# A change to a kernel

A Trainium2 kernel in Tile. Each change is traced through the code before it is run; then its result is given, and at the end why.

## The inputs

From the reference program:

~~~python
D_MODEL = 2048
BATCH = 1
SEQ = 256
DEPTH = 1
MEM_TOKENS = 256
HEAD_DIM = 64
N_Q_HEADS = 16
N_KV_HEADS = 4
Q_PER_KV = N_Q_HEADS // N_KV_HEADS
ATTN_WIDTH = N_Q_HEADS * HEAD_DIM
KV_WIDTH = N_KV_HEADS * HEAD_DIM
WINDOW = 128
BLOCK = 128
ROPE_THETA = 10000.0
CONV_WIDTH = 1024
CONV_K = 3
X_HEADS = 4
X_HEAD_DIM = 128
X_WIDTH = X_HEADS * X_HEAD_DIM
FFN_HIDDEN = -(-(8 * D_MODEL) // (3 * 256)) * 256
EPS = 1e-6
IN_SIZES = (ATTN_WIDTH, KV_WIDTH, KV_WIDTH, CONV_WIDTH, CONV_WIDTH, CONV_WIDTH, D_MODEL, D_MODEL)
IN_WIDTH = ATTN_WIDTH + 2 * KV_WIDTH + 3 * CONV_WIDTH + 2 * D_MODEL
kernel_name = "hybrid_gated_swa_shortconv_xattn_block"
_drawn_inputs = setup_inputs
def setup_inputs(seed: int = 0) -> dict:
    key = jax.random.key(seed)
    ks = jax.random.split(key, 20)
    f32 = jnp.float32
    def w(k, shape, fan_in):
        return jax.random.normal(k, shape, f32) * (fan_in ** -0.5)
    def gain(k, shape):
        return 1.0 + 0.01 * jax.random.normal(k, shape, f32)
    return {
        "x": jax.random.normal(ks[0], (BATCH, SEQ, D_MODEL), f32),
        "mem": jax.random.normal(ks[1], (BATCH, MEM_TOKENS, D_MODEL), f32),
        "g_mix": gain(ks[2], (DEPTH, D_MODEL)),
        "w_in": w(ks[3], (DEPTH, D_MODEL, IN_WIDTH), D_MODEL),
        "conv_w": w(ks[4], (DEPTH, CONV_K, CONV_WIDTH), CONV_K),
        "attn_sinks": 0.5 * jax.random.normal(ks[5], (DEPTH, N_Q_HEADS), f32),
        "w_attn_proj": w(ks[6], (DEPTH, ATTN_WIDTH, D_MODEL), ATTN_WIDTH),
        "w_conv_proj": w(ks[7], (DEPTH, CONV_WIDTH, D_MODEL), CONV_WIDTH),
        "w_mix_out": w(ks[8], (DEPTH, D_MODEL, D_MODEL), D_MODEL),
        "g_xattn": gain(ks[9], (DEPTH, D_MODEL)),
        "g_mem": gain(ks[10], (DEPTH, D_MODEL)),
        "w_xq": w(ks[11], (DEPTH, D_MODEL, X_WIDTH), D_MODEL),
        "w_xkv": w(ks[12], (DEPTH, D_MODEL, 2 * X_WIDTH), D_MODEL),
        "w_xo": w(ks[13], (DEPTH, X_WIDTH, D_MODEL), X_WIDTH),
        "g_ffn": gain(ks[14], (DEPTH, D_MODEL)),
        "w_ffn_in": w(ks[15], (DEPTH, D_MODEL, 2 * FFN_HIDDEN), D_MODEL),
        "w_ffn_out": w(ks[16], (DEPTH, FFN_HIDDEN, D_MODEL), FFN_HIDDEN),
        "g_final": gain(ks[17], (D_MODEL,)),
    }
def setup_inputs(seed=0):
    import zlib
    import numpy as np
    out = dict(_drawn_inputs(seed))
    spreads = {}
    factors = {'g_mix': 5.835,
     'attn_sinks': 200.0,
     'g_xattn': 64.0,
     'g_mem': 64.0,
     'g_ffn': 200.0,
     'g_final': 179.84}
    for name, (base, spread) in spreads.items():
        noise = np.random.default_rng([zlib.crc32(name.encode()), seed]).standard_normal(out[name].shape)
        drawn = base * np.exp(spread * noise) if base else spread * noise
        out[name] = __import__('jax').numpy.asarray(drawn.astype(out[name].dtype))
    for name, factor in factors.items():
        out[name] = (out[name] * factor).astype(out[name].dtype)
    return out
~~~

## The kernel

This version passes the check below.

~~~python
from contextlib import ExitStack, nullcontext
import numpy as np
import concourse.bass as bass
import concourse.tile as tile
from concourse import mybir
from concourse.masks import make_identity
from concourse._compat import with_exitstack
F32 = mybir.dt.float32
F32R = mybir.dt.float32r
AF = mybir.ActivationFunctionType
ALU = mybir.AluOpType
AX = mybir.AxisListType
PSUM = bass.MemoryType.PSUM
P = 128
D = 2048
T = 256
NT = T // P
KD = D // P
HD = 64
NH = 16
NKV = 4
AW = NH * HD
KVW = NKV * HD
CW = 1024
KC = CW // P
XH = 4
XHD = 128
XW = XH * XHD
FF = 5632
KF = FF // P
EPS = 1e-6
C = 512
NK = 2
NEG = -3.0e38
@with_exitstack
def hybrid_block(ctx, tc, a, out):
    nc = tc.nc
    const = ctx.enter_context(tc.tile_pool(name="const", bufs=1))
    xp = ctx.enter_context(tc.tile_pool(name="xp", bufs=1))
    wp = ctx.enter_context(tc.tile_pool(name="wp", bufs=2))
    sp = ctx.enter_context(tc.tile_pool(name="sp", bufs=3))
    tiny = ctx.enter_context(tc.tile_pool(name="tiny", bufs=4))
    acc = ctx.enter_context(tc.tile_pool(name="acc", bufs=5, space=PSUM))
    tps = ctx.enter_context(tc.tile_pool(name="tps", bufs=3, space=PSUM))
    def split(hi, lo, src):
        nc.scalar.copy(hi, src)
        nc.vector.tensor_tensor(out=lo, in0=src, in1=hi.bitcast(F32), op=ALU.subtract)
    def rows_kp(W):
        v = W.rearrange("(k p) n -> p k n", p=P)
        return lambda k0, n: v[:, k0:k0 + n, :]
    def rows_pk(W, m):
        v = W.rearrange("(c p k) n -> c p k n", p=P, k=m)
        return lambda k0, n: v[k0 // m][:, k0 % m:k0 % m + n, :]
    pending = []
    def weights(W, kt, c0, cols, hooks, lead=0):
        tiles = list(range(lead)) + list(range(lead, kt, NK))
        for i, k0 in enumerate(tiles):
            for f in (hooks or {}).get(k0, ()):
                f()
            if i:
                for _ in range(-(-len(pending) // min(len(tiles) - i, C // P))):
                    next(pending.pop(0), None)
            n = 1 if k0 < lead else min(NK, kt - k0)
            raw = wp.tile([P, NK, C], F32, tag="raw", name="raw", bufs=5)
            nc.sync.dma_start(raw[:, :n, :cols], W(k0, n)[:, :, c0:c0 + cols])
            hi = wp.tile([P, NK, C], F32R, tag="whi", name="whi", bufs=3)
            lo = wp.tile([P, NK, C], F32R, tag="wlo", name="wlo", bufs=3)
            split(hi[:, :n, :cols], lo[:, :n, :cols], raw[:, :n, :cols])
            yield k0, n, hi, lo
    def gemm_ft(W, kt, X, c0, evac, cols=C, hooks=None):
        nm = cols // P
        ps = [acc.tile([P, C], F32, tag="acc", name="acc") for _ in range(nm)]
        for k0, n, hi, lo in weights(W, kt, c0, cols, hooks):
            for m in range(nm):
                ms = slice(m * P, (m + 1) * P)
                for k in range(n):
                    kk = k0 + k
                    nc.tensor.matmul(
                        ps[m], lhsT=hi[:, k, ms], rhs=X[:, kk].rearrange("p s t -> p (s t)"),
                        start=(kk == 0), stop=False,
                    )
                    nc.tensor.matmul(
                        ps[m][:, :T], lhsT=lo[:, k, ms], rhs=X[:, kk, 0, :],
                        start=False, stop=(kk == kt - 1),
                    )
        steps = []
        for m in range(nm):
            t2 = sp.tile([P, T], F32, tag="half", name="half")
            nc.scalar.copy(t2, ps[m][:, T:])
            steps.append(evac(m, ps[m][:, :T], t2))
            next(steps[-1])
        pending.extend(steps)
    def gemm_tf(W, kt, X, c0, evac, cols=C, hooks=None, last=1, lead=0, head=1):
        ps = [acc.tile([P, C], F32, tag="acc", name="acc") for _ in range(NT)]
        def part(t, k0, n, hi, lo):
            tsl = slice(t * P, (t + 1) * P)
            o = ps[t][:, :cols]
            for k in range(n):
                kk = k0 + k
                xh, xl = X[:, kk, 0, tsl], X[:, kk, 1, tsl]
                nc.tensor.matmul(o, lhsT=xh, rhs=hi[:, k, :cols], start=(kk == 0), stop=False)
                nc.tensor.matmul(o, lhsT=xh, rhs=lo[:, k, :cols], start=False, stop=False)
                nc.tensor.matmul(o, lhsT=xl, rhs=hi[:, k, :cols], start=False, stop=(kk == kt - 1))
        held = []
        for i, wt in enumerate(weights(W, kt, c0, cols, hooks, lead)):
            held.append(wt)
            if i + 1 < head or kt - NK * last < wt[0] + wt[1] < kt:
                continue
            end = held[-1][0] + held[-1][1] == kt
            with tc.manual_schedule(engines={mybir.EngineType.PE}) if end and last > 1 else nullcontext():
                for t in range(NT):
                    for w in held:
                        part(t, *w)
                    if end:
                        evac(t, ps[t][:, :cols])
            held = []
    def add(out_, p0, p1):
        nc.vector.tensor_tensor(out=out_, in0=p0, in1=p1, op=ALU.add)
    ident = const.tile([P, P], F32, name="ident")
    make_identity(nc, ident)
    warm = const.tile([P, 1], F32, name="warm")
    nc.gpsimd.memset(warm, 0.0)
    nc.scalar.activation(warm, warm, AF.Square)
    mhalf = const.tile([P, NT], F32, name="mhalf")
    nc.gpsimd.memset(mhalf, -0.5)
    ones = const.tile([P, P], F32, name="ones")
    nc.gpsimd.memset(ones, 1.0)
    def gain(n, m):
        o = const.tile([P, KD], F32, name=n)
        if m == KD:
            nc.sync.dma_start(o, a[n][0].rearrange("(p k) -> p k", k=m))
        else:
            nc.sync.dma_start(o.rearrange("p (c k) -> p c k", k=m), a[n][0].rearrange("(c p k) -> p c k", p=P, k=m))
        return o
    g_mix = gain("g_mix", KD)
    heat = tps.tile([P, C], F32, tag="tp", name="heat")
    for i in range(32):
        nc.tensor.matmul(heat[:, :P], lhsT=ident, rhs=ident, start=True, stop=True)
    mask = const.tile([P, 2, P], F32, name="mask")
    nc.gpsimd.memset(mask, 0.0)
    nc.gpsimd.affine_select(
        out=mask[:, 1, :], in_=mask[:, 1, :], compare_op=ALU.is_ge, fill=NEG,
        base=0, pattern=[[-1, P]], channel_multiplier=1,
    )
    nc.gpsimd.affine_select(
        out=mask[:, 0, :], in_=mask[:, 0, :], compare_op=ALU.is_gt, fill=NEG,
        base=0, pattern=[[1, P]], channel_multiplier=-1,
    )
    def sumsq(src, ss):
        junk = sp.tile([P, C], F32, tag="junk", name="junk", bufs=1)
        nc.scalar.activation(junk, src, AF.Square, accum_out=ss)
    def rstd_sum(ss):
        s1 = tiny.tile([P, NT], F32, tag="s1sum", name="s1sum")
        nc.vector.tensor_reduce(s1, ss, axis=AX.X, op=ALU.add)
        return rstd_from(s1)
    def rstd_from(ss):
        n = ss.shape[1]
        ms = tiny.tile([P, n], F32, tag=f"ms{n}", name="ms")
        nc.vector.tensor_scalar(ms, ss, 1.0 / D, EPS, op0=ALU.mult, op1=ALU.add)
        r = tiny.tile([P, n], F32, tag=f"rstd{n}", name="rstd")
        nc.gpsimd.tensor_tensor(out=r, in0=ms, in1=mhalf[:, :n], op=ALU.pow)
        return r
    Q = 32
    NJ = T // Q
    sel = const.tile([P, Q], F32, name="sel")
    nc.gpsimd.tensor_tensor(out=sel, in0=ident[:, 0:Q], in1=ident[:, Q:2 * Q], op=ALU.add)
    for i in (2, 3):
        nc.gpsimd.tensor_tensor(out=sel, in0=sel, in1=ident[:, i * Q:(i + 1) * Q], op=ALU.add)
    def feat(stage, m, k0, n, kx, g, X, j0=0, nj=NJ):
        nt = nj * Q
        xt = sp.tile([P, n, nt], F32, tag="xt", name="xt", bufs=2)
        v = stage.rearrange("p j (a k) -> p k j a", k=m)
        for k in range(n):
            nc.vector.transpose(xt[:, k, :].rearrange("p (j b) -> p j b", b=Q), v[:, k0 + k, j0:j0 + nj, :])
        high_low([xt[:, k, :] for k in range(n)], kx, g, X, slice(j0 * Q, j0 * Q + nt))
    def high_low(srcs, kx, g, X, tsl=slice(0, T)):
        for k, src in enumerate(srcs):
            gk = g[:, kx + k:kx + k + 1]
            xh, xl = X[:, kx + k, 0, tsl], X[:, kx + k, 1, tsl]
            nc.scalar.activation(xh, src, AF.Copy, scale=gk)
            nc.vector.scalar_tensor_tensor(
                out=xl, in0=src, scalar=gk, in1=xh.bitcast(F32), op0=ALU.mult, op1=ALU.subtract)
    def stage_in(stage, src, i, j0=0, nj=NJ, eng=nc.sync):
        v = src.rearrange("(j b) (i f) -> i b j f", b=Q, i=P // Q)
        eng.dma_start(stage[Q * i:Q * (i + 1), j0:j0 + nj, :], v[i][:, j0:j0 + nj, :])
    def stage_rms(stage, name):
        ss = tiny.tile([P, NJ], F32, tag="ssj", name="ssj")
        for j in range(NJ):
            sumsq(stage[:, j, :], ss[:, j:j + 1])
        z = sp.tile([P, NJ, Q], F32, tag="rw", name="z", bufs=2)
        nc.vector.tensor_tensor(
            out=z, in0=ss.unsqueeze(2).broadcast_to([P, NJ, Q]), in1=sel.unsqueeze(1).broadcast_to([P, NJ, Q]),
            op=ALU.mult)
        ps = tps.tile([P, T], F32, tag="tp", name="ssp")
        nc.tensor.matmul(ps, lhsT=ones, rhs=z.rearrange("p j b -> p (j b)"), start=True, stop=True)
        w = sp.tile([P, NT, P], F32, tag="rw", name="w", bufs=2)
        nc.vector.tensor_tensor(
            out=w, in0=ps.rearrange("p (t n) -> p t n", n=P), in1=ident.unsqueeze(1).broadcast_to([P, NT, P]),
            op=ALU.mult)
        s1 = tiny.tile([P, NT], F32, tag="s1sum", name="s1sum")
        nc.vector.tensor_reduce(s1, w, axis=AX.X, op=ALU.add)
        r = rstd_from(s1)
        return r, spread(r, name)
    def bounce(c, st, eng=nc.sync):
        hd = dp.tile([T, C], F32, tag="hd", name="hd")
        eng.dma_start(hd.rearrange("(t p) f -> p t f", p=P), h[:, :, c * C:(c + 1) * C])
        for i in range(P // Q):
            stage_in(st, hd, i, eng=eng)
    def spread(r, name):
        rB = const.tile([P, T], F32, tag="rB", name=name, bufs=2)
        tp = tps.tile([P, T], F32, tag="tp", name="tp")
        for t in range(NT):
            w = sp.tile([P, P], F32, tag="rw", name="rw", bufs=2)
            nc.vector.tensor_scalar(w, ones, r[:, t:t + 1], None, op0=ALU.mult)
            nc.tensor.transpose(tp[:, t * P:(t + 1) * P], w, ident)
        nc.vector.tensor_copy(rB, tp)
        return rB
    def scale(o, rB):
        nc.vector.tensor_tensor(out=o, in0=o, in1=rB, op=ALU.mult)
    with ExitStack() as ph:
        mp = ph.enter_context(tc.tile_pool(name="mp", bufs=1))
        ap_ = ph.enter_context(tc.tile_pool(name="ap", bufs=2))
        W = rows_pk(a["w_in"][0], KD)
        x0 = mp.tile([P, NJ, C], F32, tag="x0", name="x0")
        X1 = xp.tile([P, KD, 2, T], F32R, tag="X", name="X1")
        HJ = NJ // 2
        def x_in(th):
            for i in range(P // Q):
                stage_in(x0, a["x"][0], i, th * HJ, HJ)
        def x_feat(k0, th):
            feat(x0, KD, k0, 2, k0, g_mix, X1, th * HJ, HJ)
        first = {0: [lambda: x_in(0), lambda: x_feat(0, 0)],
                 2: [lambda: x_in(1), lambda: x_feat(2, 0), lambda: x_feat(0, 1), lambda: x_feat(2, 1)]}
        for k in range(4, KD, 2):
            first[k] = [lambda k=k: feat(x0, KD, k, 2, k, g_mix, X1)]
        q_sb = mp.tile([P, NT, AW], F32, tag="sc", name="q_sb")
        k_sb = mp.tile([P, NT, KVW], F32, tag="k_sb", name="k_sb")
        v_sb = mp.tile([P, NT, KVW], F32, tag="v_sb", name="v_sb")
        def evac_q(c):
            def evac(t, p):
                if not r0:
                    r0.extend(stage_rms(x0, "r0B"))
                nc.scalar.activation(q_sb[:, t, c * C:(c + 1) * C], p, AF.Copy, scale=r0[0][:, t:t + 1])
            return evac
        r0 = []
        gemm_tf(W, KD, X1, 0, evac_q(0), hooks=first, lead=2, head=3)
        NR = 3 * KC
        rows = const.tile([NR, P], F32, name="rows")
        nc.sync.dma_start(rows, a["conv_w"][0].rearrange("j (r c) -> (j r) c", c=P))
        cols_ps = tps.tile([P, C], F32, tag="tp", name="cols_ps")
        nc.tensor.transpose(cols_ps[:, :NR], rows, ident[:NR, :NR])
        colv = const.tile([P, NR], F32, name="colv")
        nc.vector.tensor_copy(colv, cols_ps[:, :NR])
        rope = const.tile([P, NT, 2, HD // 2], F32, name="rope")
        nc.sync.dma_start(rope, a["rope_table"].rearrange("(t p) s d -> p t s d", p=P))
        sink = const.tile([P, NH], F32, name="sink")
        nc.sync.dma_start(sink, a["attn_sinks"].broadcast_to([P, NH]))
        g_x, g_mem, g_ffn = gain("g_xattn", C // P), gain("g_mem", KD), gain("g_ffn", C // P)
        gemm_tf(W, KD, X1, C, evac_q(1))
        def evac_kv(t, p):
            nc.scalar.activation(k_sb[:, t, :], p[:, :KVW], AF.Copy, scale=r0[0][:, t:t + 1])
            nc.scalar.activation(v_sb[:, t, :], p[:, KVW:], AF.Copy, scale=r0[0][:, t:t + 1])
        gemm_tf(W, KD, X1, AW, evac_kv)
        sa = mp.tile([P, KD, T], F32, tag="sa", name="sa")
        def rotary(s_sb, nh):
            for t in range(NT):
              for h0 in range(0, nh, 8):
                n8 = min(8, nh - h0)
                v = s_sb[:, t, h0 * HD:(h0 + n8) * HD].rearrange("p (h s d) -> p h s d", s=2, d=HD // 2)
                x1, x2 = v[:, :, 0, :], v[:, :, 1, :]
                cs = rope[:, t:t + 1, 0, :].broadcast_to([P, n8, HD // 2])
                sn = rope[:, t:t + 1, 1, :].broadcast_to([P, n8, HD // 2])
                tm = [sa[:, i, :].rearrange("p (h d) -> p h d", d=HD // 2)[:, :n8, :] for i in range(4)]
                tt = nc.gpsimd.tensor_tensor
                tt(out=tm[0], in0=x1, in1=cs, op=ALU.mult)
                tt(out=tm[1], in0=x2, in1=sn, op=ALU.mult)
                tt(out=tm[2], in0=x2, in1=cs, op=ALU.mult)
                tt(out=tm[3], in0=x1, in1=sn, op=ALU.mult)
                tt(out=x1, in0=tm[0], in1=tm[1], op=ALU.subtract)
                tt(out=x2, in0=tm[2], in1=tm[3], op=ALU.add)
        rotary(k_sb, NKV)
        rotary(q_sb, NH)
        yc = mp.tile([P, KC, 2, T], F32R, tag="yc", name="yc")
        for c in range(CW // C):
            zts = []
            def evac_z(m, p0, p1, zts=zts):
                if not zts:
                    zts.append(mp.tile([P, C // P, T], F32, tag="zt", name="zt"))
                zt = zts[0]
                add(zt[:, m, :], p0, p1)
                yield
                scale(zt[:, m, :], r0[1])
                scale(zt[:, m, :], r0[1])
            gemm_ft(W, KD, X1, AW + 2 * KVW + c * C, evac_z)
            def evac_c(m, p0, p1, c=c, zts=zts):
                zt = zts[0]
                cz = mp.tile([P, T + 2], F32, tag="cz", name="cz", bufs=4)
                nc.vector.memset(cz[:, 0:2], 0.0)
                add(cz[:, 2:], p0, p1)
                yield
                nc.vector.tensor_tensor(out=cz[:, 2:], in0=cz[:, 2:], in1=zt[:, m, :], op=ALU.mult)
                mm = c * (C // P) + m
                w = [colv[:, j * KC + mm:j * KC + mm + 1] for j in range(3)]
                y = zt[:, m, :]
                nc.vector.tensor_scalar(y, cz[:, 0:T], w[0], None, op0=ALU.mult)
                for j in (1, 2):
                    nc.vector.scalar_tensor_tensor(
                        out=y, in0=cz[:, j:j + T], scalar=w[j], in1=y, op0=ALU.mult, op1=ALU.add)
            gemm_ft(W, KD, X1, AW + 2 * KVW + 2 * CW + c * C, evac_c)
            def evac_b(m, p0, p1, c=c, zts=zts):
                zt = zts[0]
                mm = c * (C // P) + m
                s = sp.tile([P, T], F32, tag="s1", name="s1", bufs=4)
                add(s, p0, p1)
                yield
                scale(s, r0[1])
                nc.vector.tensor_tensor(out=s, in0=s, in1=zt[:, m, :], op=ALU.mult)
                split(yc[:, mm, 0, :], yc[:, mm, 1, :], s)
            gemm_ft(W, KD, X1, AW + 2 * KVW + CW + c * C, evac_b)
        qT = mp.tile([P, NH // 2, T], F32, tag="qT", name="qT")
        kT = mp.tile([P, 2, NKV // 2, T], F32, tag="kT", name="kT")
        ks_sb = mp.tile([P, NT, KVW], F32, tag="ks_sb", name="ks_sb")
        oT = mp.tile([P, AW // P, 2, T], F32R, tag="x0", name="oT")
        def qk_T():
            kv = k_sb.rearrange("p t (a b d) -> p t a b d", b=2, d=HD)
            kw = ks_sb.rearrange("p t (a b d) -> p t a b d", b=2, d=HD)
            for b in range(2):
                nc.gpsimd.tensor_copy(kw[:, :, :, b, :], kv[:, :, :, 1 - b, :])
            for sw, src in enumerate((k_sb, ks_sb)):
                tp = tps.tile([P, 2, T], F32, tag="tp", name="tp")
                for i in range(2):
                    for t in range(NT):
                        nc.tensor.transpose(tp[:, i, t * P:(t + 1) * P], src[:, t, i * P:(i + 1) * P], ident)
                nc.vector.tensor_copy(kT[:, sw], tp)
            for i in range(0, NH // 2, 2):
                tp = tps.tile([P, 2, T], F32, tag="tp", name="tp")
                for j in range(2):
                    for t in range(NT):
                        nc.tensor.transpose(
                            tp[:, j, t * P:(t + 1) * P], q_sb[:, t, (i + j) * P:(i + j + 1) * P], ident)
                nc.vector.tensor_copy(qT[:, i:i + 2, :], tp)
        pr = {}
        def scores(g):
            kv = g
            p_sb = ap_.tile([P, 4, 3, P], F32, tag="p_sb", name="p_sb")
            mx = tiny.tile([P, 2, 4], F32, tag="mx", name="mx")
            for t in range(NT):
                nk = t + 1
                sps = [tps.tile([P, 2, nk, P], F32, tag="tp", name="sps") for _ in range(2)]
                for j in range(2):
                    for par in range(2):
                        b = 64 * par
                        sw = 0 if par == kv % 2 else 1
                        hh = 4 * kv + 2 * j + par
                        nc.tensor.matmul(
                            sps[par][:, j].rearrange("p a b -> p (a b)"),
                            lhsT=qT[b:b + 64, hh // 2, t * P:(t + 1) * P],
                            rhs=kT[b:b + 64, sw, kv // 2, 0:nk * P],
                            start=True, stop=True,
                        )
                for par in range(2):
                    for j in range(2):
                        nc.vector.scalar_tensor_tensor(
                            out=p_sb[:, 2 * j + par, t:2 * t + 1, :], in0=sps[par][:, j], scalar=HD ** -0.5,
                            in1=mask[:, 2 - nk:2, :], op0=ALU.mult, op1=ALU.add)
                nc.vector.tensor_reduce(
                    mx[:, t, :], p_sb[:, :, t:2 * t + 1, :].rearrange("p j a b -> p j (a b)"),
                    axis=AX.X, op=ALU.max)
            skb = sink[:, 4 * kv:4 * kv + 4].unsqueeze(1).broadcast_to([P, 2, 4])
            nm = tiny.tile([P, 2, 4], F32, tag="nm", name="nm")
            nc.vector.tensor_tensor(out=mx, in0=mx, in1=skb, op=ALU.max)
            nc.vector.tensor_scalar(nm, mx, -1.0, None, op0=ALU.mult)
            es = tiny.tile([P, 2, 4], F32, tag="es", name="es")
            nc.vector.tensor_tensor(out=es, in0=skb, in1=mx, op=ALU.subtract)
            nc.scalar.activation(es, es, AF.Exp)
            sm = tiny.tile([P, 2, 4], F32, tag="sm", name="sm")
            for t in range(NT):
                for j in range(4):
                    blk = p_sb[:, j, t:2 * t + 1, :]
                    nc.scalar.activation(blk, blk, AF.Exp, bias=nm[:, t, j:j + 1], accum_out=sm[:, t, j:j + 1])
            nc.vector.tensor_tensor(out=sm, in0=sm, in1=es, op=ALU.add)
            nc.vector.reciprocal(sm, sm)
            for t in range(NT):
                for j in range(4):
                    blk = p_sb[:, j, t:2 * t + 1, :]
                    nc.vector.tensor_scalar(blk, blk, sm[:, t, j:j + 1], None, op0=ALU.mult)
            pr[g] = p_sb
        pT = {}
        def probs_T(g):
            p_sb = pr.pop(g)
            pt = ap_.tile([P, 3, 4, P], F32, tag="pt", name="pt", bufs=1)
            for b in range(3):
                tp = tps.tile([P, 4, P], F32, tag="tp", name="tp")
                for j in range(4):
                    nc.tensor.transpose(tp[:, j, :], p_sb[:, j, b, :], ident)
                nc.scalar.copy(pt[:, b], tp)
            pT[g] = pt
        def values(g):
            pt = pT.pop(g)
            vs = slice(g * HD, (g + 1) * HD)
            for t in range(NT):
                ops = tps.tile([P, 2, P], F32, tag="tp", name="ops")
                for par in range(2):
                    for kb in range(t + 1):
                        nc.tensor.matmul(
                            ops[64 * par:64 * par + 64],
                            lhsT=v_sb[:, kb, vs], rhs=pt[:, t + kb, par::2, :],
                            start=(kb == 0), stop=(kb == t),
                        )
                sl = slice(t * P, (t + 1) * P)
                split(oT[:, 2 * g:2 * g + 2, 0, sl], oT[:, 2 * g:2 * g + 2, 1, sl], ops)
        sc = mp.tile([P, KD, T], F32, tag="sc", name="sc")
        steps = {
            0: [qk_T], 1: [lambda: scores(0)], 2: [lambda: probs_T(0), lambda: scores(1)],
            3: [lambda: values(0), lambda: probs_T(1), lambda: scores(2)],
            4: [lambda: values(1), lambda: probs_T(2), lambda: scores(3)],
            5: [lambda: values(2), lambda: probs_T(3)], 6: [lambda: values(3)],
        }
        i = 0
        for dst, base in ((sa, AW + 2 * KVW + 3 * CW), (sc, AW + 2 * KVW + 3 * CW + D)):
            for c in range(D // C):
                hooks = {4 * j + 2: [f] for j, f in enumerate(steps.get(i, ()))}
                i += 1
                def evac_g(m, p0, p1, c=c, dst=dst):
                    o = dst[:, c * (C // P) + m, :]
                    add(o, p0, p1)
                    yield
                    scale(o, r0[1])
                    nc.scalar.activation(o, o, AF.Sigmoid)
                gemm_ft(W, KD, X1, base + c * C, evac_g, hooks=hooks)
        MG = xp.tile([P, KD, 2, T], F32R, tag="X", name="MG")
        for c in range(D // C):
            def evac_a(m, p0, p1, c=c):
                mm = c * (C // P) + m
                s = sp.tile([P, T], F32, tag="s1", name="s1", bufs=4)
                add(s, p0, p1)
                yield
                nc.vector.tensor_tensor(out=sa[:, mm, :], in0=s, in1=sa[:, mm, :], op=ALU.mult)
            def evac_m(m, p0, p1, c=c):
                mm = c * (C // P) + m
                s = sp.tile([P, T], F32, tag="s1", name="s1", bufs=4)
                add(s, p0, p1)
                yield
                nc.vector.tensor_tensor(out=s, in0=s, in1=sc[:, mm, :], op=ALU.mult)
                nc.vector.tensor_tensor(out=s, in0=s, in1=sa[:, mm, :], op=ALU.add)
                split(MG[:, mm, 0, :], MG[:, mm, 1, :], s)
            gemm_ft(rows_kp(a["w_attn_proj"][0]), AW // P, oT, c * C, evac_a)
            gemm_ft(rows_kp(a["w_conv_proj"][0]), KC, yc, c * C, evac_m)
        while pending:
            next(pending.pop(0), None)
    def residual(c, ss, r=None):
        def evac(t, p):
            o = h[:, t, c * C:(c + 1) * C]
            if r is None:
                nc.vector.tensor_tensor(out=o, in0=p, in1=o, op=ALU.add)
            else:
                nc.vector.scalar_tensor_tensor(
                    out=o, in0=p, scalar=r[:, t:t + 1], in1=o, op0=ALU.mult, op1=ALU.add)
            sumsq(o, ss[:, t, c:c + 1])
        return evac
    hp = ctx.enter_context(tc.tile_pool(name="hp", bufs=1))
    dp = ctx.enter_context(tc.tile_pool(name="dp", bufs=2, space=bass.MemoryType.DRAM))
    h = hp.tile([P, NT, D], F32, name="h")
    with ExitStack() as ph:
        cp = ph.enter_context(tc.tile_pool(name="cp", bufs=1))
        cap = ph.enter_context(tc.tile_pool(name="cap", bufs=2))
        mem = cp.tile([P, NJ, C], F32, tag="mem", name="mem")
        xv = a["x"][0].rearrange("(t p) d -> p t d", p=P)
        XM = cp.tile([P, KD, 2, T], F32R, tag="XM", name="XM")
        X2 = xp.tile([P, KD, 2, T], F32R, tag="X", name="X2")
        ss1 = tiny.tile([P, NT, D // C], F32, tag="ssc", name="ss1")
        rm, hs = [], {}
        def h_stage(c):
            hs[c] = cp.tile([P, NJ, P], F32, tag="hst", name="hst", bufs=4)
            bounce(c, hs[c])
        def h_feat(c, k, g, X):
            feat(hs[c], C // P, k, 2, c * (C // P) + k, g, X)
        def mem_feat(k):
            feat(mem, KD, k, 2, k, g_mem, XM)
        for c in range(D // C):
            hooks = {4: [lambda: nc.gpsimd.dma_start(h[:, :, c * C:(c + 1) * C], xv[:, :, c * C:(c + 1) * C])]}
            if c < 2:
                hooks[8] = [lambda: stage_in(mem, a["mem"][0], 2 * c, eng=nc.gpsimd)]
                hooks[12] = [lambda: stage_in(mem, a["mem"][0], 2 * c + 1, eng=nc.gpsimd)]
            else:
                for i in range(4):
                    hooks[2 + 4 * i] = [lambda i=i: mem_feat((c - 2) * KD // 2 + 2 * i)]
            if c:
                hooks[4].append(lambda: h_stage(c - 1))
            if c == D // C - 1:
                hooks[4].append(lambda: rm.extend(stage_rms(mem, "rmB")))
            gemm_tf(rows_kp(a["w_mix_out"][0]), KD, MG, c * C, residual(c, ss1), hooks=hooks)
        xkT = cp.tile([P, XH, T], F32, tag="xkT", name="xkT")
        xs = cp.tile([P, NJ * C], F32, tag="mem", name="xs")
        xqT = xs[:, :XH * T].rearrange("p (h t) -> p h t", h=XH)
        xvs = xs[:, XH * T:XH * T + NT * XW].rearrange("p (t f) -> p t f", t=NT)
        xp_sb = xs[:, XH * T + NT * XW:XH * T + NT * XW + XH * NT * T].rearrange("p (h t m) -> p h t m", h=XH, t=NT)
        def evac_xk(m, p0, p1):
            add(xkT[:, m, :], p0, p1)
            yield
            scale(xkT[:, m, :], rm[1])
        hooks = {0: [lambda: h_stage(D // C - 1)]}
        for i in range(6):
            hooks[2 * i + 4] = [lambda i=i: h_feat(i // 2, i % 2 * 2, g_x, X2)]
        gemm_ft(rows_pk(a["w_xkv"][0], KD), KD, XM, 0, evac_xk, hooks=hooks)
        def evac_xq(m, p0, p1):
            add(xqT[:, m, :], p0, p1)
            yield
        HW = XW // 2
        def evac_xv(half):
            def evac(t, p):
                nc.scalar.activation(xvs[:, t, half * HW:(half + 1) * HW], p, AF.Copy, scale=rm[0][:, t:t + 1])
            return evac
        hooks = {2: [lambda: h_feat(D // C - 1, 0, g_x, X2)], 6: [lambda: h_feat(D // C - 1, 2, g_x, X2)]}
        gemm_tf(rows_pk(a["w_xkv"][0], KD), KD, XM, XW, evac_xv(0), cols=HW, hooks=hooks)
        gemm_ft(rows_pk(a["w_xq"][0], C // P), KD, X2, 0, evac_xq)
        r1 = rstd_sum(ss1)
        SC = XHD ** -0.5
        rs = tiny.tile([P, 2, NT], F32, tag="rs", name="rs")
        nc.vector.tensor_scalar(rs[:, 0, :], r1, SC, None, op0=ALU.mult)
        nc.vector.tensor_scalar(rs[:, 1, :], r1, -SC, None, op0=ALU.mult)
        mx = tiny.tile([P, XH, NT], F32, tag="xmx", name="xmx")
        sm = tiny.tile([P, XH, NT], F32, tag="xsm", name="xsm")
        pts = {}
        xo = cp.tile([P, XH, 2, T], F32R, tag="xo", name="xo")
        def xscores(hh):
            sps = tps.tile([P, NT, T], F32, tag="tp", name="sps")
            for t in range(NT):
                nc.tensor.matmul(sps[:, t], lhsT=xqT[:, hh, t * P:(t + 1) * P], rhs=xkT[:, hh, :],
                                 start=True, stop=True)
            nc.vector.tensor_reduce(mx[:, hh, :], sps, axis=AX.X, op=ALU.max)
            nc.vector.tensor_tensor(out=mx[:, hh, :], in0=mx[:, hh, :], in1=rs[:, 1, :], op=ALU.mult)
            for t in range(NT):
                nc.scalar.activation(xp_sb[:, hh, t, :], sps[:, t], AF.Exp, scale=rs[:, 0, t:t + 1],
                                     bias=mx[:, hh, t:t + 1], accum_out=sm[:, hh, t:t + 1])
            nc.vector.reciprocal(sm[:, hh, :], sm[:, hh, :])
            for t in range(NT):
                nc.vector.tensor_scalar(xp_sb[:, hh, t, :], xp_sb[:, hh, t, :], sm[:, hh, t:t + 1], None,
                                        op0=ALU.mult)
        def xprobs_T(hh):
            pt = cap.tile([P, NT, T], F32, tag="xpt", name="xpt", bufs=XH)
            tp = tps.tile([P, NT, T], F32, tag="tp", name="tp")
            for mb in range(NT):
                for t in range(NT):
                    nc.tensor.transpose(tp[:, mb, t * P:(t + 1) * P], xp_sb[:, hh, t, mb * P:(mb + 1) * P], ident)
            nc.scalar.copy(pt, tp)
            pts[hh] = pt
        def xvalues(hh):
            pt = pts[hh]
            ops = tps.tile([P, T], F32, tag="tp", name="ops")
            for mb in range(NT):
                nc.tensor.matmul(ops, lhsT=xvs[:, mb, hh * XHD:(hh + 1) * XHD], rhs=pt[:, mb, :],
                                 start=(mb == 0), stop=(mb == NT - 1))
            split(xo[:, hh, 0, :], xo[:, hh, 1, :], ops)
        hooks = {i: [lambda i=i: xscores(i // 2)] for i in range(0, 2 * XH, 2)}
        for i in range(XH):
            hooks[2 * i + 8] = [lambda i=i: xprobs_T(i)]
        hooks[12] += [lambda: xvalues(0)]
        hooks[14] += [lambda: xvalues(1)]
        gemm_tf(rows_pk(a["w_xkv"][0], KD), KD, XM, XW + HW, evac_xv(1), cols=HW, hooks=hooks)
        ss2 = tiny.tile([P, NT, D // C], F32, tag="ssc", name="ss2")
        X3 = xp.tile([P, KD, 2, T], F32R, tag="X", name="X3")
        def h_turn(c, k):
            tp = tps.tile([P, 2, T], F32, tag="tp", name="tp")
            m = C // P
            for i in range(2):
                for t in range(NT):
                    nc.tensor.transpose(
                        tp[:, i, t * P:(t + 1) * P], h[:, t, c * C + k + i:(c + 1) * C:m], ident)
            high_low([tp[:, i, :] for i in range(2)], c * m + k, g_ffn, X3)
        for c in range(D // C):
            if c:
                hooks = {0: [lambda: h_turn(c - 1, 0)], 2: [lambda: h_turn(c - 1, 2)]}
            else:
                hooks = {2: [lambda: xvalues(2), lambda: xvalues(3)]}
            gemm_tf(rows_kp(a["w_xo"][0]), XH, xo, c * C, residual(c, ss2), hooks=hooks)
    with ExitStack() as ph:
        fp = ph.enter_context(tc.tile_pool(name="fp", bufs=1))
        gT = fp.tile([P, KF, 2, T], F32R, tag="gT", name="gT")
        Wi = rows_pk(a["w_ffn_in"][0], C // P)
        r2 = []
        for c in range(FF // C):
            sts = []
            def evac_1(m, p0, p1, sts=sts):
                if not sts:
                    sts.append(fp.tile([P, C // P, T], F32, tag="st", name="st"))
                st = sts[0]
                add(st[:, m, :], p0, p1)
                yield
                if not r2:
                    r2.append(rstd_sum(ss2))
                    r2.append(spread(r2[0], "r2B"))
                scale(st[:, m, :], r2[1])
                nc.scalar.activation(st[:, m, :], st[:, m, :], AF.Silu)
            def evac_2(m, p0, p1, c=c, sts=sts):
                st = sts[0]
                mm = c * (C // P) + m
                s = sp.tile([P, T], F32, tag="s1", name="s1", bufs=4)
                add(s, p0, p1)
                yield
                nc.vector.tensor_tensor(out=s, in0=s, in1=st[:, m, :], op=ALU.mult)
                split(gT[:, mm, 0, :], gT[:, mm, 1, :], s)
            hooks = {} if c else {2: [lambda: h_turn(D // C - 1, 0)], 6: [lambda: h_turn(D // C - 1, 2)]}
            gemm_ft(Wi, KD, X3, c * C, evac_1, hooks=hooks)
            gemm_ft(Wi, KD, X3, FF + c * C, evac_2)
        ss3 = [tiny.tile([P, D // C], F32, tag=f"ss3{t}", name="ss3") for t in range(NT)]
        late = xp.tile([P, D + NT * C], F32, tag="X", name="late")
        gf = late[:, :D]
        og = [late[:, D + t * C:D + (t + 1) * C] for t in range(NT)]
        ov = out[0].rearrange("(t p) d -> p t d", p=P)
        def last_residual(c):
            def evac(t, p):
                o = h[:, t, c * C:(c + 1) * C]
                nc.vector.scalar_tensor_tensor(
                    out=o, in0=p, scalar=r2[0][:, t:t + 1], in1=o, op0=ALU.mult, op1=ALU.add)
                sumsq(o, ss3[t][:, c:c + 1])
                end = c == D // C - 1
                nc.vector.tensor_tensor(out=og[t] if end else o, in0=o, in1=gf[:, c * C:(c + 1) * C], op=ALU.mult)
                if end:
                    store(t)
            return evac
        def store(t):
            s1 = tiny.tile([P, 1], F32, tag="s13", name="s13")
            nc.vector.tensor_reduce(s1, ss3[t], axis=AX.X, op=ALU.add)
            r3 = rstd_from(s1)
            for c in range(D // C):
                o = h[:, t, c * C:(c + 1) * C]
                src = og[t] if c == D // C - 1 else o
                if c % 2:
                    nc.scalar.activation(o, src, AF.Copy, scale=r3)
                else:
                    nc.vector.tensor_scalar(o, src, r3, None, op0=ALU.mult)
                nc.sync.dma_start(ov[:, t, c * C:(c + 1) * C], o)
        for c in range(D // C):
            hooks = None if c else {8: [lambda: nc.sync.dma_start(
                gf, a["g_final"].unsqueeze(0).broadcast_to([P, D]))]}
            gemm_tf(rows_kp(a["w_ffn_out"][0]), KF, gT, c * C, last_residual(c), hooks=hooks, last=3 if c == D // C - 1 else 1)
def _rope_table():
    half = HD // 2
    inv = np.float32(10000.0) ** (-np.arange(half, dtype=np.float32) / np.float32(half))
    ang = np.arange(T, dtype=np.float32)[:, None] * inv.astype(np.float32)[None, :]
    return np.stack([np.cos(ang), np.sin(ang)], axis=1).astype(np.float32)
_INS = ["x", "mem", "g_mix", "w_in", "conv_w", "attn_sinks", "w_attn_proj", "w_conv_proj", "w_mix_out",
        "g_xattn", "g_mem", "w_xq", "w_xkv", "w_xo", "g_ffn", "w_ffn_in", "w_ffn_out", "g_final"]
def kernel(**inputs):
    import concourse.bacc as bacc
    from concourse.bass_utils import run_bass_kernel_spmd
    nc = bacc.Bacc("TRN2", target_bir_lowering=False, num_devices=1)
    arrays, aps = {}, {}
    host = {n: np.ascontiguousarray(inputs[n]) for n in _INS}
    host["rope_table"] = _rope_table()
    for n, v in host.items():
        arrays[f"in_{n}"] = v
        aps[n] = nc.dram_tensor(f"in_{n}", v.shape, mybir.dt.from_np(v.dtype), kind="ExternalInput").ap()
    out = nc.dram_tensor("out_0", (1, T, D), F32, kind="ExternalOutput").ap()
    with tile.TileContext(nc, schedule_with_timeline_sim=True) as tc:
        hybrid_block(tc, aps, out)
    r = run_bass_kernel_spmd(nc, [arrays], core_ids=[0])
    return r.results[0]["out_0"]
~~~

## The check

Each version is built for the chip and then run in the instruction-level simulator with its race detector on. The run must end, and the outputs must be finite and agree with the reference within bounds. A version can fail by a data race, a semaphore race, a deadlock, NaN or inf, wrong values, a read of memory that it has not written, or a refusal by the build. The simulator fills memory that was never written with NaN and refuses most reads of bytes that still belong to an earlier tile. Tile gives a tile its slot at its first write; tiles of one tag take their slots in the order in which the code first writes them, while other ready work may be reordered; a deadlock over slots is found when the kernel is built.

## Change 1, to the kernel above

~~~diff
--- before.py
+++ after.py
@@ -90,7 +90,7 @@
             steps.append(evac(m, ps[m][:, :T], t2))
             next(steps[-1])
         pending.extend(steps)
-    def gemm_tf(W, kt, X, c0, evac, cols=C, hooks=None, last=1, lead=0, head=1):
+    def gemm_tf(W, kt, X, c0, evac, cols=C, hooks=None, last=1, lead=0):
         ps = [acc.tile([P, C], F32, tag="acc", name="acc") for _ in range(NT)]
         def part(t, k0, n, hi, lo):
             tsl = slice(t * P, (t + 1) * P)
@@ -102,9 +102,9 @@
                 nc.tensor.matmul(o, lhsT=xh, rhs=lo[:, k, :cols], start=False, stop=False)
                 nc.tensor.matmul(o, lhsT=xl, rhs=hi[:, k, :cols], start=False, stop=(kk == kt - 1))
         held = []
-        for i, wt in enumerate(weights(W, kt, c0, cols, hooks, lead)):
+        for wt in weights(W, kt, c0, cols, hooks, lead):
             held.append(wt)
-            if i + 1 < head or kt - NK * last < wt[0] + wt[1] < kt:
+            if kt - NK * last < wt[0] + wt[1] < kt:
                 continue
             end = held[-1][0] + held[-1][1] == kt
             with tc.manual_schedule(engines={mybir.EngineType.PE}) if end and last > 1 else nullcontext():
@@ -134,7 +134,7 @@
         return o
     g_mix = gain("g_mix", KD)
     heat = tps.tile([P, C], F32, tag="tp", name="heat")
-    for i in range(32):
+    for i in range(20):
         nc.tensor.matmul(heat[:, :P], lhsT=ident, rhs=ident, start=True, stop=True)
     mask = const.tile([P, 2, P], F32, name="mask")
     nc.gpsimd.memset(mask, 0.0)
@@ -229,10 +229,9 @@
                 stage_in(x0, a["x"][0], i, th * HJ, HJ)
         def x_feat(k0, th):
             feat(x0, KD, k0, 2, k0, g_mix, X1, th * HJ, HJ)
-        first = {0: [lambda: x_in(0), lambda: x_feat(0, 0)],
-                 2: [lambda: x_in(1), lambda: x_feat(2, 0), lambda: x_feat(0, 1), lambda: x_feat(2, 1)]}
-        for k in range(4, KD, 2):
-            first[k] = [lambda k=k: feat(x0, KD, k, 2, k, g_mix, X1)]
+        first = {k: [lambda k=k: feat(x0, KD, k, 2, k, g_mix, X1)] for k in range(4, KD, 2)}
+        first[0] = [lambda: x_in(0), lambda: x_feat(0, 0), lambda: x_feat(2, 0)]
+        first[2] = [lambda: x_in(1), lambda: x_feat(0, 1), lambda: x_feat(2, 1)]
         q_sb = mp.tile([P, NT, AW], F32, tag="sc", name="q_sb")
         k_sb = mp.tile([P, NT, KVW], F32, tag="k_sb", name="k_sb")
         v_sb = mp.tile([P, NT, KVW], F32, tag="v_sb", name="v_sb")
@@ -243,7 +242,7 @@
                 nc.scalar.activation(q_sb[:, t, c * C:(c + 1) * C], p, AF.Copy, scale=r0[0][:, t:t + 1])
             return evac
         r0 = []
-        gemm_tf(W, KD, X1, 0, evac_q(0), hooks=first, lead=2, head=3)
+        gemm_tf(W, KD, X1, 0, evac_q(0), hooks=first, lead=2)
         NR = 3 * KC
         rows = const.tile([NR, P], F32, name="rows")
         nc.sync.dma_start(rows, a["conv_w"][0].rearrange("j (r c) -> (j r) c", c=P))
~~~

### Trace

1. The hunks, in the diff's order.
   - `gemm_tf` signature: the parameter `head=1` is removed.
   - Loop in `gemm_tf`: `enumerate` and the term `i + 1 < head` go. This touches when `held` is flushed, so the order of matmuls into the two `acc` banks against the hooks inside `weights`.
   - `heat`: 20 warm-up matmuls instead of 32, into `heat[:, :P]`, tag `tp`.
   - `first`: `x_feat(2, 0)` moves from hook 2 to hook 0. Hook 2 keeps `x_in(1), x_feat(0, 1), x_feat(2, 1)`. Touches `x0`, `X1`, and tag `xt` (2 slots).
   - First call: `head=3` is dropped, `lead=2` stays.

2. Other callers of `gemm_tf`. Does removing `head` alter them? With the old default, `i + 1 < 1` is false for every i, so the remaining test `kt - NK * last < wt[0] + wt[1] < kt` decides as before. The only call naming `head` is the first one, and it has been edited, so no stray keyword remains. For `last=3` and kt = 44 the range is 38 < end < 44, so ends 40 and 42 are held and flushed at 44, unchanged. This closes.

3. The flush test in the first call. kt = 16, NK = 2, last = 1, so the test is 14 < end < 16. With `lead=2`, `tiles = [0, 1, 2, 4, ..., 14]`, with n = 1, 1, 2, 2, ..., 2 and ends 1, 2, 4, 6, ..., 16. No end equals 15, so `continue` is never taken. Each yielded tile is consumed by `part` at once. Before the change, tiles 0 and 1 were held because i + 1 was 1 and 2, and the first flush came at i = 2, after the hook of k0 = 2 had run.

4. The warm-up. Each of the 20 matmuls has `start=True, stop=True` and writes `heat[:, :P]`; nothing reads `heat`. Fewer of them changes only timing. The slot of tag `tp` is taken at the first of them, as before.

5. Hook 0, now three entries. `x_in(0)` runs `stage_in(x0, a["x"][0], i, 0, 4)` for i = 0..3 and fills all 128 partitions of `x0[:, 0:4, :]`. `x_feat(0, 0)` and `x_feat(2, 0)` call `feat` with j0 = 0, nj = 4, and read `v[:, k0 + k, 0:4, :]`. Does the moved call read anything not yet loaded? It reads only j in 0..3, which `x_in(0)` wrote just before. Its two `xt` tiles of [128, 2, 128] use the two slots of the tag, and each is read out by its own `high_low`. This closes on `v[:, k0 + k, j0:j0 + nj, :]`.

6. What hook 0 writes in `X1`. `high_low` gets `slice(j0 * Q, j0 * Q + nt)` with Q = 32 and nt = 4 * 32 = 128, so the slice is 0:128. After hook 0, `X1[:, 0..3, 0..1, 0:128]` is written. `X1[:, :, :, 128:256]` has no writer yet.

7. First trip of the consumer. The generator at i = 0, k0 = 0 runs hook 0, loads `raw`, splits it into `hi` and `lo`, and yields (0, 1, hi, lo). `held` has one entry, the test is 14 < 1, false, and `end` is 1 == 16, false. The loop `for t in range(NT)` then runs.
   - t = 0: `tsl` = 0:128; `xh = X[:, 0, 0, 0:128]` and `xl = X[:, 0, 1, 0:128]`, both written in step 6.
   - t = 1: `tsl` = 128:256; `xh = X[:, 0, 0, 128:256]` and `xl = X[:, 0, 1, 128:256]`. The matmuls `nc.tensor.matmul(o, lhsT=xh, rhs=hi[...], start=True, ...)` take these as stationary operand.

8. Question: has anything written `X1[:, 0, :, 128:256]` before that trip? The only writers for k = 0 are `x_feat(0, 0)` (columns 0:128) and `x_feat(0, 1)` (j0 = 4, columns 128:256). The latter stands in `first[2] = [lambda: x_in(1), lambda: x_feat(0, 1), lambda: x_feat(2, 1)]`. `weights` runs hooks by `(hooks or {}).get(k0, ())` only when it reaches k0 = 2, its third trip, which the consumer asks for only after finishing trips 0 and 1. The staging rows `x0[:, 4:8, :]` are not even loaded at that point. The `pending` list is empty this early, so no deferred step writes there either.

9. Could the scheduler move the later write in front of the read? The dependency is tracked from the order in which the code issues accesses. Here the matmul read comes first and the ScalarE and VectorE writes of the same bytes come later, which is a write-after-read. The write is made to wait for the matmul, so the order is fixed the wrong way round on every schedule. It is therefore an ordered access and not a race.

10. Second trip. i = 1, k0 = 1, no hook 1. `part(1, 1, 1, ...)` reads `X1[:, 1, 0..1, 128:256]`, equally unwritten. Third trip, k0 = 2: hook 2 runs first, so `X1[:, 2..3, :, 128:256]` is written before its matmuls. From k0 = 4 on `feat` uses the default nj = 8 and fills 0:256. In the last trip, k0 = 14, both halves are there. The fault is limited to k = 0 and 1 with t = 1.

11. What the bytes hold. `X1` is the first tile of tag `X` in `xp`, which has `bufs=1`, and its slot is taken at the writes of step 6. No earlier tile of the tag has filled those columns, so the bytes are memory never written. There is no value there that would be right by luck. Had the read gone on, NaN would enter `ps[1]` at kk = 0, and the later matmuls with `start=False` add onto it; the Trainium skill's PSUM page says a matmul without `first_mm` accumulates where the written bit is set. `evac_q(0)` would then carry it into `q_sb[:, 1, 0:512]`.

12. Slots of the weight tiles. Tags `whi` and `wlo` have 3 slots; formerly three tiles were held at once, now one. Slot pressure only falls, and `acc` still takes two of five banks. No deadlock arises here.

13. Weighing. The hunks for `heat`, the other callers and the moved `x_feat(2, 0)` close. The removal of the hold does not: the t = 1 matmuls of k0 = 0 and 1 precede the only writes of `X1[:, 0:2, :, 128:256]` in issue order, certain on every schedule. The first failure to be met is the read of unwritten SBUF by the fourth matmul of the first GEMM; NaN in an output would be its consequence and is the second possibility. The forecast is a failure by reading memory never written.

Verdict before the run: it reads memory that it has not written, or goes out of bounds (chance of passing: 2 in 100).

### Result

The version read memory that it had not written, or went out of bounds.

~~~text
RuntimeError: Attempt to read data for sbuf tensor X1_130 (id: 14) accessed memory that's uninitialized
~~~

## Trying a fix

Step 8 found it: `X1_130` (id 14) is `X1`, whose columns 128:256 for k = 0 and 1 are read on trips 0 and 1, before hook 2 fills them. A repair can load and write that half in hook 0, which keeps the hold removed.

~~~diff
--- before.py
+++ after.py
@@ -231,6 +231,6 @@
             feat(x0, KD, k0, 2, k0, g_mix, X1, th * HJ, HJ)
         first = {k: [lambda k=k: feat(x0, KD, k, 2, k, g_mix, X1)] for k in range(4, KD, 2)}
-        first[0] = [lambda: x_in(0), lambda: x_feat(0, 0), lambda: x_feat(2, 0)]
-        first[2] = [lambda: x_in(1), lambda: x_feat(0, 1), lambda: x_feat(2, 1)]
+        first[0] = [lambda: x_in(0), lambda: x_feat(0, 0), lambda: x_feat(2, 0), lambda: x_in(1), lambda: x_feat(0, 1)]
+        first[2] = [lambda: x_feat(2, 1)]
         q_sb = mp.tile([P, NT, AW], F32, tag="sc", name="q_sb")
         k_sb = mp.tile([P, NT, KVW], F32, tag="k_sb", name="k_sb")
~~~

Hook 0 now writes both halves of `X1` for k = 0 and 1 before the first trip's matmuls, and hook 2 completes k = 2 and 3 before the third trip. Three `feat` calls in one hook share the two `xt` slots, but each tile is read out by its own `high_low`, so a slot comes free without waiting on later code. Accumulation order per bank is unchanged. A second hidden fault is unlikely. Chance of passing: 95 in 100.

The patched version passed the check.

The run confirms that writing both halves for k = 0 and 1 in hook 0 ends the fault, in the simulator; the patched version was not run on a chip. It cures it and keeps the hold removed. What it gives up: the four loads of `x_in(1)` now stand, in the order of the code, ahead of the first weight load on `nc.sync`. A hold in `gemm_tf` would also serve, but takes back that hunk.

## Why change 1 failed

The deciding rule is Tile's: it orders accesses to the same bytes as the code issues them, so a write issued after a read waits for that read and cannot supply it. Before the change, `head=3` held the first two weight tiles until hook 2 had run. On a chip the values would be wrong too (inferred, not run): the `t` = 1 matmuls for k = 0 and 1 would consume whatever SBUF held, spoiling `q_sb[:, 1, 0:512]`.

The trace in hindsight. Steps 7 and 8 decided it. Recounting bears out the tile list with ends 1, 2, 4, the width 128 from four blocks of 32, the fourth matmul as the first bad one, and the 38 to 44 window of the last GEMM. The result settles which of step 13's two possibilities is met: the checker stops at the read itself, before any NaN reaches an output. The patched version keeps 20 `heat` matmuls and the moved `x_feat(2, 0)`, which supports steps 4 and 5, though no run tested either alone.

To carry over. When a change makes reads come earlier in the code, as by removing a hold that delays a GEMM's first flush, check that the code issued before each of them has written every byte that it reads; here that means the columns of all `t` slices, not only the first half.
